# A change to a kernel

A Trainium2 kernel in Tile for eight cores. Each change is traced through the code before it is run; then its result is given, and at the end why.

## The inputs

From the reference program:

~~~python
D_MODEL = 1024
BATCH = 1
SEQ = 256
DEPTH = 2
GRID_W = 64
CTX_LEN = 256
QBLK = 128
EPS = 1e-6
NEG_INF = -1e30
ROPE_DIM = 64
ROPE_BASE = 10000.0
N_MOD = 9
FFN_DIM = 2816
FFN_RES = 0.5
N_BRANCH = 3
DIFF_D = 64
DIFF_HEADS = D_MODEL // (2 * DIFF_D)
DIFF_V = 2 * DIFF_D
WIN_HEAD_DIM = 64
WIN_Q_HEADS = D_MODEL // WIN_HEAD_DIM
WIN_KV_HEADS = WIN_Q_HEADS // 4
WIN_GROUP = WIN_Q_HEADS // WIN_KV_HEADS
WINDOW = 128
WIN_SCALE = WIN_HEAD_DIM ** -0.5
MLA_HEADS = D_MODEL // 128
MLA_Q_RANK = 384
MLA_KV_RANK = 256
MLA_NOPE = 128
MLA_ROPE = ROPE_DIM
MLA_V = 128
MLA_SCALE = (MLA_NOPE + MLA_ROPE) ** -0.5
MIX_SPLITS = (
    DIFF_HEADS * 2 * DIFF_D,
    DIFF_HEADS * 2 * DIFF_D,
    DIFF_HEADS * DIFF_V,
    WIN_Q_HEADS * WIN_HEAD_DIM,
    WIN_KV_HEADS * WIN_HEAD_DIM,
    WIN_KV_HEADS * WIN_HEAD_DIM,
    MLA_Q_RANK,
    MLA_KV_RANK,
    MLA_ROPE,
    N_BRANCH * D_MODEL,
)
MIX_IN = sum(MIX_SPLITS)
_drawn_inputs = setup_float32
def setup_float32(seed: int = 0) -> dict:
    key = jax.random.key(0)
    ks = jax.random.split(key, 19)
    nrm = lambda k, shape, scale: scale * jax.random.normal(k, shape, jnp.float32)
    return {
        'x': nrm(ks[0], (BATCH, SEQ, D_MODEL), 1.0),
        'c': nrm(ks[1], (BATCH, D_MODEL), 1.0),
        'ctx': nrm(ks[2], (BATCH, CTX_LEN, D_MODEL), 1.0),
        'c_ctx': nrm(ks[3], (D_MODEL,), 1.0),
        'ada_w': nrm(ks[4], (DEPTH, D_MODEL, N_MOD * D_MODEL), 0.3 * D_MODEL ** -0.5),
        'ada_b': nrm(ks[5], (DEPTH, N_MOD * D_MODEL), 0.02),
        'norm_g': 1.0 + nrm(ks[6], (DEPTH, 6, D_MODEL), 0.02),
        'ffn_w_in': nrm(ks[7], (DEPTH, 2, D_MODEL, 2 * FFN_DIM), D_MODEL ** -0.5),
        'ffn_w_out': nrm(ks[8], (DEPTH, 2, FFN_DIM, D_MODEL), FFN_DIM ** -0.5),
        'mix_w_in': nrm(ks[9], (DEPTH, D_MODEL, MIX_IN), D_MODEL ** -0.5),
        'diff_lambda': nrm(ks[10], (DEPTH, 4, DIFF_D), 0.1),
        'diff_subln_g': 1.0 + nrm(ks[11], (DEPTH, DIFF_V), 0.02),
        'win_sink': nrm(ks[12], (DEPTH, WIN_Q_HEADS), 0.5),
        'mla_q_norm_g': 1.0 + nrm(ks[13], (DEPTH, MLA_Q_RANK), 0.02),
        'mla_kv_norm_g': 1.0 + nrm(ks[14], (DEPTH, MLA_KV_RANK), 0.02),
        'mla_w_uq': nrm(ks[15], (DEPTH, MLA_Q_RANK, MLA_HEADS * (MLA_NOPE + MLA_ROPE)), MLA_Q_RANK ** -0.5),
        'mla_w_ukv': nrm(ks[16], (DEPTH, MLA_KV_RANK, MLA_HEADS * (MLA_NOPE + MLA_V)), MLA_KV_RANK ** -0.5),
        'branch_w': nrm(ks[17], (DEPTH, N_BRANCH, D_MODEL, D_MODEL), D_MODEL ** -0.5),
        'mix_w_out': nrm(ks[18], (DEPTH, D_MODEL, D_MODEL), D_MODEL ** -0.5),
    }
def setup_float32(seed=0):
    import zlib
    import numpy as np
    out = dict(_drawn_inputs(seed))
    spreads = {}
    factors = {'norm_g': 5.389,
     'diff_lambda': 5.383,
     'diff_subln_g': 8.0,
     'win_sink': 8.0,
     'mla_q_norm_g': 8.0,
     'mla_kv_norm_g': 8.0}
    for name, (base, spread) in spreads.items():
        noise = np.random.default_rng([zlib.crc32(name.encode()), seed]).standard_normal(out[name].shape)
        drawn = base * np.exp(spread * noise) if base else spread * noise
        out[name] = jnp.asarray(drawn.astype(out[name].dtype))
    for name, factor in factors.items():
        out[name] = (out[name] * factor).astype(out[name].dtype)
    return out
def setup_inputs():
    return {k: jnp.asarray(v).astype(jnp.bfloat16) for k, v in setup_float32(0).items()}
~~~

## The kernel

This version passes the check below. Parts that the changes do not touch are left out, as marked.

~~~python
import math
import numpy as np
import concourse.bass as bass
from concourse import mybir
BF = mybir.dt.bfloat16
F16 = mybir.dt.float16
F32 = mybir.dt.float32
AF = mybir.ActivationFunctionType
ALU = mybir.AluOpType
AX = mybir.AxisListType
ALL = ("core_a", "core_b", "hbm")
NCORE = 8
G8 = [list(range(8))]
D = 1024
KB = 8
EPS = 1e-6
FF = 352
MT = [(0, 128), (128, 128), (256, 96)]
def input_shard_spec():
    return {
        "x": (None, ALL, None),
        "ctx": (None, ALL, None),
        "mla_w_uq": (None, None, ALL),
        "mla_w_ukv": (None, None, ALL),
        "branch_w": (None, None, None, ALL),
    }
# ... lines 27 to 46 left out
SWAP = [i ^ 16 for i in range(32)]
def kernel(tc, ins, outs):
    nc = tc.nc
    from contextlib import ExitStack
    with ExitStack() as st:
        _body(tc, nc, ins, outs[0], st)
def _body(tc, nc, ins, out, st):
    V, S, GP = nc.vector, nc.scalar, nc.gpsimd
    def nosync(after, before):
        tc.add_manual_dep(
            after.ins, before.ins.name,
            mybir.DependencyInfo(mybir.DependencyClass.NoSync, mybir.DependencyReason.DATA), reason="order")
# ... lines 59 to 61 left out
        def _chain(cls, i):
            if cls.last is not None:
                nosync(i, cls.last)
            cls.last = i
            return i
        @classmethod
        def matmul(cls, *a, **k):
            return cls._chain(nc.tensor.matmul(*a, **k))
        @classmethod
        def transpose(cls, *a, **k):
            return cls._chain(nc.tensor.transpose(*a, **k))
    PE.last = None
    class After:
        def __init__(self, eng, ins):
            self.eng, self.first = eng, ins
        def __getattr__(self, name):
            def f(*a, **k):
                i = getattr(self.eng, name)(*a, **k)
                nosync(i, self.first)
                return i
            return f
# ... lines 83 to 88 left out
    tmp = st.enter_context(tc.sbuf_pool(name="tmp", bufs=2))
    pbig = st.enter_context(tc.psum_pool(name="pbig", bufs=4))
    ppj = st.enter_context(tc.psum_pool(name="ppj", bufs=2))
    ptp = st.enter_context(tc.psum_pool(name="ptp", bufs=1))
    pu = st.enter_context(tc.psum_pool(name="pu", bufs=1))
    sy = nc.sync
    sm0 = cst.tile([16, 128], BF, name="sm0")
    sy.dma_start(out=sm0[0:8, :], in_=ins["c"].rearrange("o (k p) -> (o k) p", p=128))
    idf = cst.tile([128, 128], F32, name="idf")
    S.dma_start(out=idf[:], in_=nc.inline_tensor(ident_np, name="c_ident")[:, :])
    S.dma_start(out=sm0[8:16, :], in_=ins["c_ctx"].rearrange("(k p) -> k p", p=128))
    xin = tmp.tile([64, D], BF, name="xin", tag="rpa2", bufs=1)
    S.dma_start(out=xin[0:32, :], in_=ins["x"][0, :, :])
    S.dma_start(out=xin[32:64, :], in_=ins["ctx"][0, :, :])
    S.preload_act_table_set("natural_log_exp_and_others")
    sm1 = cst.tile([96, 128], BF, name="sm1")
    sm2 = cst.tile([18, 128], BF, name="sm2")
    sm3 = cst.tile([12, 128], BF, name="sm3")
# ... lines 107 to 110 left out
    def wdma(o, i):
        ins_ = sy.dma_start(out=o, in_=i)
        if gate[0] is not None:
            tc.add_manual_dep(
                ins_.ins, gate[0].ins.name,
                mybir.DependencyInfo(mybir.DependencyClass.Sync, mybir.DependencyReason.DATA), reason="weight gate")
            gate[0] = None
        if len(whist) >= depth[0]:
            tc.add_manual_dep(
                ins_.ins, whist[-depth[0]].ins.name,
                mybir.DependencyInfo(mybir.DependencyClass.Sync, mybir.DependencyReason.DATA), reason="weight pacing")
        whist.append(ins_)
    def wdma_k(t, src, parts=2):
        n = 8 // parts
        for h in range(parts):
            wdma(t[:, n * h : n * h + n, :], src[:, n * h : n * h + n, :])
    def load_ada(l, b0, n, t):
        src = ins["ada_w"][l].rearrange("(k p) n -> p k n", p=128)
        wdma_k(t, src[:, :, bass.ds(pid * (n * 128) + b0 * 128, n * 128)], parts=2 if n < 6 else 4 if n < 9 else 8)
    ada0 = wp.tile([128, KB * 1216], BF, name="ada0", tag="wmix")
# ... lines 131 to 133 left out
    def load_bias(l, b0, n, r0):
        sy.dma_start(
            out=sm2[r0 : r0 + n, :],
            in_=ins["ada_b"][l, bass.ds(pid * (n * 128) + b0 * 128, n * 128)].rearrange("(i p) -> i p", p=128),
        )
# ... lines 139 to 141 left out
    S.dma_start(out=sm1[:], in_=ins["norm_g"].rearrange("l s (k p) -> (l s k) p", p=128))
    def load_ffn(l, f):
        n = 4 if (l, f) == (0, 0) else 2
        win = wp.tile([128, KB, 2, FF], BF, name=f"win{l}{f}", tag="win")
        src = ins["ffn_w_in"][l, f].rearrange("(k p) (h j) -> p k h j", p=128, h=2)
        for h in range(2):
            wdma_k(win[:, :, h, :], src[:, :, h, bass.ds(pid * FF, FF)], n)
        if (l, f) == (1, 1):
            return win, None
        wout = wp.tile([128, 3, D], BF, name=f"wout{l}{f}", tag="wout")
        for k, (m0, M) in enumerate(MT):
            wdma(wout[0:M, k, :], ins["ffn_w_out"][l, f, bass.ds(pid * FF + m0, M), :])
        return win, wout
    wlast = {}
    def load_last_pair(t, r):
        src = ins["ffn_w_out"][1, 1, r * FF : r * FF + 256, :]
        wdma(t, src.rearrange("(k p) n -> p k n", p=128))
        wlast[r, 0], wlast[r, 1] = t[:, 0, :], t[:, 1, :]
    def load_last_rest(t, r):
        wdma(t[0:96, :], ins["ffn_w_out"][1, 1, r * FF + 256 : r * FF + 352, :])
        wlast[r, 2] = t[0:96, :]
    def load_last_a():
        t = wp.tile([128, KB * 1216], BF, name="wlast_m", tag="wmix")[:, 0 : 9 * D].rearrange("p (k n) -> p k n", k=9)
        for r in range(4):
            load_last_pair(t[:, 2 * r : 2 * r + 2, :], r)
        load_last_rest(t[:, 8, :], 0)
    def load_last_b():
        depth[0] = 3
        for i in range(2):
            t = wp.tile([128, 3, D], BF, name=f"wlast_o{i}", tag="wout")
            load_last_pair(t[:, 0:2, :], 4 + i)
            load_last_rest(t[:, 2, :], 1 + i)
        t = wp.tile([128, KB, 2, FF], BF, name="wlast_i", tag="win")
        t = t[:].rearrange("p k h j -> p (k h j)")[:, 0 : 5 * D].rearrange("p (k n) -> p k n", k=5)
        load_last_pair(t[:, 0:2, :], 6)
        y = ap_.tile([128, 2, D], BF, name="wlast_y", tag="Y1", bufs=1)
# ... lines 178 to 180 left out
        y = ap_.tile([128, 2, D], BF, name="wlast_p", tag="P1", bufs=1)
# ... lines 182 to 189 left out
    cosT = cst.tile([128, 256], F32, name="cosT")
    wdma(o=cosT[:], i=nc.inline_tensor(cos_np, name="c_cos")[:, :])
    sinT = cst.tile([128, 256], F32, name="sinT")
    wdma(o=sinT[:], i=nc.inline_tensor(sin_np, name="c_sin")[:, :])
    maskT = cst.tile([128, 2, 128], F32, name="maskT")
    wdma(o=maskT[:], i=nc.inline_tensor(mask_np, name="c_mask")[:, :, :])
    oneh = cst.tile([128, 8], F32, name="oneh")
# ... lines 197 to 200 left out
    dl = cst.tile([128, 512], BF, name="dl")
    wdma(o=dl[:], i=ins["diff_lambda"].rearrange("l a d -> (l a d)").partition_broadcast(128))
    sink = cst.tile([128, 2, 2], BF, name="sink")
    for l in range(2):
        wdma(o=sink[:, l, :], i=ins["win_sink"][l, bass.ds(pid * 2, 2)].partition_broadcast(128))
    NW = 1216
    def load_mix(l):
        w = wp.tile([128, KB, NW], BF, name=f"wmix{l}", tag="wmix")
        src = ins["mix_w_in"][l].rearrange("(k p) n -> p k n", p=128)
        def ld(dst, width, base, off):
            wdma_k(w[:, :, dst : dst + width], src[:, :, bass.ds(off + base, width)])
# ... lines 212 to 219 left out
        uq = wp.tile([128, 3, 192], BF, name=f"uq{l}", tag="uq")
        wdma(uq[:], ins["mla_w_uq"][l].rearrange("(k p) n -> p k n", p=128))
        ukv = wp.tile([128, 2, 256], BF, name=f"ukv{l}", tag="ukv")
# ... lines 223 to 226 left out
    def load_mix2(l):
        bw = wp.tile([128, 3, KB, 128], BF, name=f"bw{l}", tag="bw", bufs=1)
        for b in range(3):
            wdma_k(bw[:, b, :, :], ins["branch_w"][l, b].rearrange("(k p) n -> p k n", p=128))
        wo = wp.tile([128, KB, D], BF, name=f"wo{l}", tag="wo", bufs=1)
        wdma_k(wo[:], ins["mix_w_out"][l].rearrange("(k p) n -> p k n", p=128), 4)
        return bw, wo
# ... lines 234 to 236 left out
    def batch_b():
        depth[0] = 2
        mixw2[0] = load_mix2(0)
        ffn_w[0, 1] = load_ffn(0, 1)
        adaw[1] = wp.tile([128, KB * 1216], BF, name="ada1", tag="wmix")[:, 0 : KB * 1152].rearrange(
            "p (k n) -> p k n", k=KB)
        load_ada(1, 0, 9, adaw[1])
        ffn_w[1, 0] = load_ffn(1, 0)
        depth[0] = 1
        mixw[1] = load_mix(1)
        depth[0] = 2
        load_last_a()
    def batch_c():
        mixw2[1] = load_mix2(1)
        ffn_w[1, 1] = load_ffn(1, 1)
    identh = cst.tile([128, 128], F16, name="identh")
    V.tensor_copy(identh[:], idf[:])
    identb = cst.tile([128, 128], BF, name="identb")
    V.tensor_copy(identb[:], idf[:])
    onesb = cst.tile([128, 128], BF, name="onesb")
    V.memset(onesb[:], 1.0)
    onesd = cst.tile([128, 128], BF, name="onesd")
    V.memset(onesd[:], 1.0 / D)
    onesf = cst.tile([128, 128], F32, name="onesf")
    V.memset(onesf[:], 1.0)
    p0 = ptp.tile([128, 16], BF, name="p0", tag="tp")
    PE.transpose(p0[:], sm0[:], identb[0:16, 0:16])
    cT = p0[:].rearrange("p (s k) -> p s k", s=2)
    th = tmp.tile([128, 2, KB], F32, name="th_c", tag="thc")
# ... lines 266 to 269 left out
    sc = tmp.tile([128, 2, KB], F32, name="sc", tag="scc")
    silu = cst.tile([128, 2, 2, KB], F16, name="silu")
# ... lines 272 to 275 left out
    def exchange(dst, src, stream, **kind):
        n0 = len(nc.cur_bb.bb.instructions)
        def new():
            return [
                i for i in nc.cur_bb.bb.instructions[n0:]
                if isinstance(i, mybir.InstRemoteDMABroadcastHostgenTriggerAnt)]
        with tc.collective(replica_groups=G8, shared_outs=[dst], sems=1, stream=stream) as cc:
            ready = new()
            if len(triggers) >= 2:
                for i in ready:
                    tc.add_manual_dep(
# ... lines 287 to 292 left out
    def ag(dst, src, pat="R p f -> S p R f", stream=None):
        exchange(dst, src, stream, repeat=pat)
    def a2a(dst, src, pat="R p S f -> S p R f", stream=None):
        exchange(dst, src, stream, rearrange=pat)
    mods = {}
    def ada_part(l, adat, m0, n, r0, pe_after=None, v_after=None):
        ps = ppj.tile([128, n, 4], F32, name=f"ada_ps{l}{m0}", tag="pj")
# ... lines 300 to 307 left out
        own = cst.tile([128, n, 2], F32, name=f"own{l}{m0}")
        hi = tmp.tile([128, n, 2], F32, name=f"adhi{l}{m0}", tag=f"adhi{m0}")
# ... lines 310 to 314 left out
        g = cst.tile([128, n * KB, 2], F32, name=f"mods{l}{m0}")
# ... lines 316 to 319 left out
    def mk_coef(l, which, parts="AG"):
        shift, scale, gate = 3 * which, 3 * which + 1, 3 * which + 2
        if "A" in parts:
            A = cst.tile([128, KB, 2], F32, name=f"A{l}{which}")
            V.scalar_tensor_tensor(
                A[:], mods[l, scale], 1.0,
                nT[:, l, 2 * which, :].unsqueeze(2).to_broadcast([128, KB, 2]), ALU.add, ALU.mult)
            coef[l, which] = (A, mods[l, shift], None)
        if "G" in parts:
            Gt = cst.tile([128, KB, 2], F32, name=f"G{l}{which}")
            V.scalar_tensor_tensor(
                Gt[:], mods[l, gate], 1.0 if which == 1 else 0.5,
                nT[:, l, 2 * which + 1, :].unsqueeze(2).to_broadcast([128, KB, 2]), ALU.mult, ALU.mult)
            coef[l, which] = coef[l, which][0:2] + (Gt,)
    epsT = cst.tile([128, 1], F32, name="epsT")
    V.memset(epsT[:], EPS)
    def rsqrt(src, shape, name):
        v = tmp.tile(shape, F32, name=name + "v", tag=f"rv{shape[1:]}")
        S.activation(v[:], src, AF.Ln, bias=epsT[:])
        r = tmp.tile(shape, F32, name=name + "r", tag=f"rr{shape[1:]}")
        S.activation(r[:], v[:], AF.Exp, scale=-0.5)
        return r
    def bc_t(a):
        return a.unsqueeze(2).to_broadcast([128, KB, 32])
    def bc_k(a):
        return a.unsqueeze(1).to_broadcast([128, KB, 32])
    def sumsq(src, nm):
        sq = tmp.tile([128, KB, 32], BF, name=nm + "sq", tag="sq")
        S.activation(sq[:], src, AF.Square)
        return sq
    def sumsq_mm(sq, nm):
        ps = ppj.tile([128, 32], F32, name=nm + "ss", tag="pj")
        for k in range(KB):
            PE.matmul(ps[:], lhsT=onesd[:], rhs=sq[:, k, :], start=(k == 0), stop=(k == KB - 1))
        return ps
    xres = {}
    hg_op = []
    def pre_norm(s, l, which, nm):
        xr = xres[s]
        sq = sumsq(xr[:], nm + "p")
        A, Sh, _ = coef[l, which]
        xa = tmp.tile([128, KB, 32], F32, name=nm + "xa", tag="xa")
        hg_op.append(V.tensor_tensor(xa[:], xr[:], bc_t(A[:, :, s]), ALU.mult))
        yield
        ss = sumsq_mm(sq, nm + "p")
        rs = rsqrt(ss[:], [128, 32], nm + "pr")
        V.tensor_tensor(xa[:], xa[:], bc_k(rs[:]), ALU.mult)
        hg_op.append(hgather(s, xa, Sh, nm))
    def hgather(s, xa, Sh, nm):
        g = ap_.tile([128, KB, 256], F16, name=nm + "hg", tag=f"hg{s}", bufs=1)
        hm = tmp.tile([128, KB, 32], F16, name=nm + "hm", tag="hm")
        gs = g[:].rearrange("p k (r t) -> p k r t", r=8)
        n = KB if s == 1 else 4
        for h in range(0, KB, n):
            k = slice(h, h + n)
            i = V.tensor_tensor(
                hm[:, k, :], xa[:, k, :], Sh[:, k, s].unsqueeze(2).to_broadcast([128, n, 32]), ALU.add)
            ag(gs[:, k], hm[:, k, :], "R p k t -> S p k R t", stream=f"g{s}{h}")
        hg[s] = g
        return i
    def post_norm(s, l, which, P, nm):
        if which == 1:
            Y = tmp.tile([128, 8, 32], F16, name=nm + "Y", tag=f"Mg{s}", bufs=1)
            a2a(Y[:], P[:].rearrange("p (s t) -> p s t", s=8), stream=f"y{s}")
            yield
            ps = ppj.tile([128, KB, 32], F32, name=nm + "ys", tag="pj")
# ... lines 386 to 390 left out
        else:
            Y = ap_.tile([128, 8, 256], F16, name=nm + "Y", tag=f"Y{s}", bufs=1)
            a2a(Y[:], P[:].rearrange("p s k t -> p s (k t)"), stream=f"y{s}")
            yield
            ps = ppj.tile([128, KB, 32], F32, name=nm + "ys", tag="pj")
# ... lines 396 to 401 left out
        yg = tmp.tile([128, KB, 32], F32, name=nm + "yg", tag="xa")
# ... lines 403 to 407 left out
        xn = ap_.tile([128, KB, 32], F32, name=nm + "xn", tag=f"xres{s}", bufs=2)
        V.tensor_tensor(xn[:], yg[:], xres[s][:], ALU.add)
        xres[s] = xn
    def post_pre(s, l, which, P, nm, nxt):
        yield from post_norm(s, l, which, P, nm)
        if nxt is not None:
            yield from pre_norm(s, l if nxt else l + 1, nxt, nm + "n")
    def run(g):
        for _ in g:
            pass
    def step(g, n=1):
        for _ in range(n):
            next(g, None)
    def evac_partial(psy, P, j):
        o = P[:, :, 2 * j : 2 * j + 2, :].rearrange("p s k t -> p k s t")
        i = psy[:].rearrange("p k (s t) -> p k s t", s=8)
        if j % 2 == 1:
            S.activation(o, i, AF.Copy)
        else:
            V.tensor_copy(o, i)
    class Ffn:
        def __init__(self, s, l, f, nm):
            self.s, self.nm = s, nm
            self.win, self.wout = ffn_w[l, f]
            self.z = tmp.tile([128, 3, 256], F16, name=nm + "z", tag=f"z{s}", bufs=1)
        def up(self, hg, mi):
            m0, M = MT[mi]
            nm = self.nm
            pa = ppj.tile([128, 256], F32, name=nm + f"a{mi}", tag="pj")
            pb = pbig.tile([128, 256], F32, name=nm + f"b{mi}", tag="big")
            for h, ps in ((0, pa), (1, pb)):
# ... lines 439 to 442 left out
                if h == 0:
                    a = tmp.tile([128, 256], F32, name=nm + f"ca{mi}", tag="ffa")
                    V.tensor_scalar(a[0:M, :], pa[0:M, :], -44.0, None, ALU.max)
                    e = tmp.tile([128, 256], F32, name=nm + f"e{mi}", tag="ffe")
                    S.activation(e[0:M, :], a[0:M, :], AF.Exp, scale=-1.0)
                    S.activation(e[0:M, :], e[0:M, :], AF.Ln, bias=1.0)
                    S.activation(e[0:M, :], e[0:M, :], AF.Exp, scale=-1.0)
                    yield
            V.tensor_tensor(a[0:M, :], a[0:M, :], pb[0:M, :], ALU.mult)
            self.v = V.tensor_tensor(self.z[0:M, mi, :], e[0:M, :], a[0:M, :], ALU.mult)
        def down(self):
            nm = self.nm
            P = self.P = ap_.tile([128, 8, KB, 32], F16, name=nm + "P", tag=f"P{self.s}", bufs=1)
            psy = []
            def mms(j, i, kt):
                mb = 2 * j + i
                K = MT[kt][1]
                PE.matmul(
                    psy[j][:, i, :], lhsT=self.wout[0:K, kt, mb * 128 : mb * 128 + 128], rhs=self.z[0:K, kt, :],
                    start=(kt == 0), stop=(kt == 2))
            def begin(j):
                psy.append(pbig.tile([128, 2, 256], F32, name=nm + f"y{j}", tag="big"))
                mms(j, 0, 0)
                mms(j, 0, 1)
            for j in range(3):
                begin(j)
            yield
            for j in range(4):
                if j == 3:
                    begin(j)
                mms(j, 0, 2)
                for kt in range(3):
                    mms(j, 1, kt)
                evac_partial(psy[j], P, j)
                yield
    def rope(dst, src, cs, sn, P, n, nm):
        c_ = cs.unsqueeze(1).to_broadcast([P, n, 256])
        s_ = sn.unsqueeze(1).to_broadcast([P, n, 256])
        sh = tmp.tile([128, n, 256], F32, name=nm + "sh", tag=f"rsh{n}", bufs=1)
        V.stream_shuffle(sh[0:P].rearrange("p n t -> p (n t)"), src.rearrange("p n t -> p (n t)"), SWAP)
        a = tmp.tile([128, n, 256], F32, name=nm + "ra", tag=f"rpa{n}", bufs=1)
        V.tensor_tensor(a[0:P], src, c_, ALU.mult)
        V.tensor_tensor(sh[0:P], sh[0:P], s_, ALU.mult)
        V.tensor_tensor(dst, a[0:P], sh[0:P], ALU.add)
    SC = 0.125
    MSC = (192.0) ** -0.5
    def mix(l, prev):
        last = l == 1
        w, uq, ukv = mixw[l]
        nm = f"m{l}"
        qs = [0] if last else [0, 1]
        def proj_to(o, s, c0, M=128):
            for k in range(KB):
                i = PE.matmul(o, lhsT=w[:, k, c0 : c0 + M], rhs=hg[s][:, k, :], start=(k == 0), stop=(k == KB - 1))
            return i
        def proj(s, c0, tagn):
            ps = ppj.tile([128, 256], F32, name=nm + tagn, tag="pj")
            proj_to(ps[:], s, c0)
            return ps
        L = {}
        after_dve = []
        def latent(s):
            ps = ppj.tile([128, 256], F32, name=nm + f"lat{s}", tag="pj")
            first = proj_to(ps[:], s, 512)
            if s == 0:
                gate[0] = first
                (batch_c if last else batch_b)()
            LPf = tmp.tile([128, 130], F32, name=nm + f"LP{s}", tag="LP")
            LP = LPf[:].bitcast(F16)
            sq = tmp.tile([128, 256], BF, name=nm + f"lsq{s}", tag="lsq")
            S.activation(sq[:], ps[:], AF.Square)
            yield
            pss = ppj.tile([128, 2], F32, name=nm + f"lss{s}", tag="pj")
            for tb in range(2):
                PE.matmul(pss[:, tb : tb + 1], lhsT=sq[:, tb * 128 : tb * 128 + 128], rhs=onesb[:, 0:1], start=True, stop=True)
            V.tensor_copy(LPf[:, 128:130], pss[:])
            if s == 0:
                rope(LP[:, 0:256].unsqueeze(1), ps[:].unsqueeze(1), cosL[:, l, :], sinL[:], 128, 1, nm + "lr")
            else:
                S.activation(LP[:, 0:256], ps[:], AF.Copy, scale=gown[:, l : l + 1])
            Lg = ap_.tile([128, 8, 130], F32, name=nm + f"L{s}", tag=f"L{s}", bufs=1)
            ag(Lg[:], LPf[:], stream="m")
            L[s] = (Lg[:].bitcast(F16), Lg[:, :, 128:130])
        DKQ = ap_.tile([128, 4, 256], F16, name=nm + "DKQ", tag="DKQ")
        WKQ = ap_.tile([128, 4, 256], F16, name=nm + "WKQ", tag="WKQ")
        KN = ap_.tile([128, 512], F16, name=nm + "KN", tag="KN")
        VD = ap_.tile([128, 4, 192], F16, name=nm + "VD", tag="VD")
        VM = ap_.tile([128, 4, 128], F16, name=nm + "VM", tag="VM")
        QN, QR, TG = {}, {}, {}
        def qk(s, T, cq, ck, tagn):
            ps = pbig.tile([128, 2, 256], F32, name=nm + tagn + str(s), tag="big")
            if s == 0:
                proj_to(ps[:, 0, :], 0, cq)
                proj_to(ps[:, 1, :], 0, ck)
                yield
                nonlocal V
                if after_dve:
                    V = After(nc.vector, after_dve[0])
                rope(T[:, 0:2, :], ps[:], cosT[:], sinT[:], 128, 2, nm + tagn)
                V = nc.vector
            else:
                proj_to(ps[:, 0, :], 1, ck)
                if 1 in qs:
                    proj_to(ps[:, 1, :], 1, cq)
                    S.activation(T[:, 2:4, :], ps[:], AF.Copy)
                else:
                    S.activation(T[:, 2, :], ps[:, 0, :], AF.Copy)
                yield
        def vals(s, tb):
            pv = ppj.tile([128, 256], F32, name=nm + f"v{s}{tb}", tag="pj")
            for k in range(KB):
                PE.matmul(
                    pv[:, 0:192], lhsT=hg[s][:, k, tb * 128 : tb * 128 + 128], rhs=w[:, k, 1024:1216],
                    start=(k == 0), stop=(k == KB - 1))
            S.activation(VD[:, 2 * s + tb, :], pv[:, 0:192], AF.Copy)
        def gate_(s, b):
            if b == 0:
                TG[s] = ap_.tile([128, 3, 256], F32, name=nm + f"TG{s}", tag=f"TG{s}")
            ps = proj(s, 640 + b * 128, f"g{s}{b}")
            a = TG[s][:, b, :]
            V.tensor_scalar(a, ps[:], -44.0, None, ALU.max)
            S.activation(a, a, AF.Exp, scale=-1.0)
            S.activation(a, a, AF.Ln, bias=1.0)
            S.activation(a, a, AF.Exp, scale=-1.0)
        rsq = {}
        pin, pin_act = [], []
        def mla_up(s):
            Lg, stat = L[s]
            sv = tmp.tile([128, 2, 2], F32, name=nm + f"sv{s}", tag="sv")
            i = V.tensor_tensor(sv[:, 0, :], stat[:, 0, :], stat[:, 1, :], ALU.add)
            if s == 0:
                nosync(i, hg_op[-1])
            V.tensor_tensor(sv[:, 1, :], stat[:, 3, :], stat[:, 4, :], ALU.add)
            V.tensor_tensor(sv[:, 0, :], sv[:, 0, :], stat[:, 2, :], ALU.add)
            pin.append(V.tensor_scalar(sv[:, 0, :], sv[:, 0, :], 256.0 / 384.0, None, ALU.mult))
            rs = tmp.tile([128, 4], F32, name=nm + f"lrs{s}", tag="lrs")
            S.activation(sv[:], sv[:], AF.Ln, bias=epsT[:], scale=1.0 / 256.0)
            pin_act.append(S.activation(rs[:], sv[:].rearrange("p a b -> p (a b)"), AF.Exp, scale=-0.5))
            if s in qs:
                rq = tmp.tile([128, 2], F32, name=nm + f"rq{s}", tag="rq")
                V.tensor_scalar(rq[:], rs[:, 0:2], MSC, None, ALU.mult)
                rsq[s] = rq
            dg = tmp.tile([128, 2, 128], F32, name=nm + f"dg{s}", tag="dg", bufs=1)
            i = V.tensor_tensor(
                dg[:], idf[:].unsqueeze(1).to_broadcast([128, 2, 128]),
                rs[:, 2:4].unsqueeze(2).to_broadcast([128, 2, 128]), ALU.mult)
            if s == 0:
                after_dve[:] = [i]
            yield
            psb = ppj.tile([128, 256], F32, name=nm + f"psb{s}", tag="pj")
            PE.matmul(psb[:], lhsT=onesf[:], rhs=dg[:].rearrange("p a b -> p (a b)"), start=True, stop=True)
            rb = tmp.tile([128, 256], F32, name=nm + f"rb{s}", tag="rb")
            V.tensor_copy(rb[:], psb[:])
            yield
            ps = ppj.tile([128, 256], F32, name=nm + f"kn{s}", tag="pj")
            for k in range(2):
                PE.matmul(ps[:], lhsT=ukv[:, k, 0:128], rhs=Lg[:, 3 + k, 0:256], start=(k == 0), stop=(k == 1))
            V.tensor_tensor(KN[:, s * 256 : s * 256 + 256], ps[:], rb[:], ALU.mult)
            if s in qs:
                yield
                ps = ppj.tile([128, 256], F32, name=nm + f"qr{s}", tag="pj")
                for k in range(3):
                    PE.matmul(ps[0:64, :], lhsT=uq[:, k, 128:192], rhs=Lg[:, k, 0:256], start=(k == 0), stop=(k == 2))
                QR[s] = ap_.tile([64, 256], F16, name=nm + f"QR{s}", tag=f"QR{s}")
                if s == 0:
                    rope(QR[s][:].unsqueeze(1), ps[0:64, :].unsqueeze(1), cosT[0:64, :], sinT[0:64, :], 64, 1, nm + "qrr")
                else:
                    S.activation(QR[s][:], ps[0:64, :], AF.Copy)
                yield
                ps = ppj.tile([128, 256], F32, name=nm + f"qn{s}", tag="pj")
                for k in range(3):
                    PE.matmul(ps[:], lhsT=uq[:, k, 0:128], rhs=Lg[:, k, 0:256], start=(k == 0), stop=(k == 2))
                QN[s] = ap_.tile([128, 256], F16, name=nm + f"QN{s}", tag=f"QN{s}")
                S.activation(QN[s][:], ps[:], AF.Copy)
            for tb in range(2):
                yield
                pv = ppj.tile([128, 256], F32, name=nm + f"vm{s}{tb}", tag="pj")
                for k in range(2):
                    PE.matmul(
                        pv[:, 0:128], lhsT=Lg[:, 3 + k, tb * 128 : tb * 128 + 128], rhs=ukv[:, k, 128:256],
                        start=(k == 0), stop=(k == 1))
                S.activation(VM[:, 2 * s + tb, :], pv[:, 0:128], AF.Copy, scale=rs[:, 2 + tb : 3 + tb])
        Yg = {}
        class Pair:
            def __init__(self, s, emits, scale, un, sink=False, light=False):
                self.light = light
                self.s, self.un, self.nk = s, un, 512 if s == 0 else 256
                nk = self.nk
                mx = tmp.tile([128, 2], F32, name=un + "mx", tag="mx", bufs=4)
                pss = []
                for c in range(2):
                    pss.append(pbig.tile([128, 512], F32, name=un + f"S{c}", tag="big"))
                rest = [emits[c](pss[c]) for c in range(2)]
                for c in range(2):
                    ps = pss[c]
                    if rest[c] is not None:
                        rest[c]()
                    i = V.reduce_max(mx[:, c : c + 1], ps[:, 0:nk], AX.X, negate=True)
                    while pin:
                        nosync(i, pin.pop())
                nb_ = tmp.tile([128, 2], F32, name=un + "nb", tag="nb", bufs=4)
                den = tmp.tile([128, 2], F32, name=un + "den", tag="den", bufs=4)
                sc = [scale, scale]
                if sink:
                    V.scalar_tensor_tensor(nb_[:], mx[:], scale, sinkn[:, l, :], ALU.mult, ALU.min)
                elif isinstance(scale, float):
                    V.tensor_scalar(nb_[:], mx[:], scale, None, ALU.mult)
                else:
                    V.tensor_tensor(nb_[:], mx[:], scale[:], ALU.mult)
                    sc = [scale[:, 0:1], scale[:, 1:2]]
                self.Pt = []
                for c in range(2):
                    Pt = tmp.tile([128, 512], F16, name=un + f"P{c}", tag="Pt", bufs=4)
                    i = S.activation(
                        Pt[:, 0:nk], pss[c][:, 0:nk], AF.Exp, bias=nb_[:, c : c + 1], scale=sc[c],
                        accum_out=den[:, c : c + 1])
                    while pin_act:
                        nosync(i, pin_act.pop())
                    self.Pt.append(Pt)
                if sink:
                    es = tmp.tile([128, 2], F32, name=un + "es", tag="es", bufs=2)
                    V.tensor_tensor(es[:], nb_[:], sinkf[:, l, :], ALU.add)
                    S.activation(es[:], es[:], AF.Exp)
                    V.tensor_tensor(den[:], den[:], es[:], ALU.add)
                self.rc = tmp.tile([128, 2], F32, name=un + "rc", tag="rc", bufs=4)
                V.reciprocal(self.rc[:], den[:])
            def turn(self):
                nb = self.nk // 128
                pT = ptp.tile([128, 2, 4, 128], F16, name=self.un + "pT", tag="tp")
                self.PT = []
                for c in range(2):
                    for b in range(nb):
                        PE.transpose(pT[:, c, b, :], self.Pt[c][:, b * 128 : b * 128 + 128], identh[:])
                for c in range(2):
                    T = tmp.tile([128, 4, 128], F16, name=self.un + f"PT{c}", tag="PT", bufs=4)
                    if c == 0 or self.light:
                        V.tensor_copy(T[:, 0:nb, :], pT[:, c, 0:nb, :])
                    else:
                        S.activation(T[:, 0:nb, :], pT[:, c, 0:nb, :], AF.Copy)
                    self.PT.append(T)
            def pv(self, c, U, Vt):
                nb = self.nk // 128
                b0 = 0 if self.s == 0 else 2
                for b in range(nb):
                    PE.matmul(U, lhsT=self.PT[c][:, b, :], rhs=Vt(b0 + b), start=(b == 0), stop=(b == nb - 1))
        def kq(s, T, r0, qb):
            q = T[r0 : r0 + 64, 0 if s == 0 else 3, qb * 128 : qb * 128 + 128]
            k = T[r0 : r0 + 64, 1:3, :] if s == 0 else T[r0 : r0 + 64, 2, :]
            return q, k.rearrange("p a t -> p (a t)") if s == 0 else k
        def gather(s, b, yh, gain=None):
            un = nm + f"y{s}{b}"
            pt = ppj.tile([128, 2, 128], F16, name=un + "yt", tag="pj")
            for qb in range(2):
                PE.transpose(pt[:, qb, :], yh[:, qb, :], identh[:])
            pay = tmp.tile([128, 256], F16, name=un + "pay", tag="pay")
            src = pt[:].rearrange("p a b -> p (a b)")
            if gain is None:
                S.activation(pay[:], src, AF.Copy)
            else:
                S.activation(pay[:], src, AF.Copy, scale=gain)
            Yt = ap_.tile([128, 8, 256], F16, name=nm + f"Yg{s}{b}", tag=["Y", "P", "hg"][b] + str(s), bufs=1)
            ag(Yt[:], pay[:], stream=f"h{s}{b}")
            Yg[s, b] = Yt
        class Diff:
            b = 0
            def __init__(self, s):
                self.s = s
                self.p = {}
                self.nq = 2
            def scores(self, qb):
                def emit(c):
                    def f(ps):
                        q, k = kq(self.s, DKQ, 64 * c, qb)
                        PE.matmul(ps[:, 0 : 512 if self.s == 0 else 256], lhsT=q, rhs=k, start=True, stop=True)
                    return f
                if qb == 0:
                    s = self.s
                    self.yu = tmp.tile([128, 2, 128], F32, name=nm + f"yu{s}", tag="yu")
                    self.ssq = tmp.tile([128, 2], F32, name=nm + f"ssq{s}", tag="ssq")
                self.p[qb] = Pair(self.s, [emit(0), emit(1)], SC, nm + f"d{self.s}{qb}")
                rc = self.p[qb].rc
                V.tensor_tensor(rc[:, 1:2], rc[:, 1:2], nlam[:, l : l + 1], ALU.mult)
            def turn(self, qb):
                self.p[qb].turn()
            def values(self, qb):
                if qb == 0:
                    self.U = pu.tile([128, 2, 2, 128], F32, name=nm + f"dU{self.s}", tag="u")
                U, yu, rc = self.U, self.yu, self.p[qb].rc
                for c in range(2):
                    self.p[qb].pv(c, U[:, qb, c, :], lambda b: VD[:, b, 0:128])
                V.tensor_scalar(yu[:, qb, :], U[:, qb, 0, :], rc[:, 0:1], None, ALU.mult)
                V.scalar_tensor_tensor(yu[:, qb, :], U[:, qb, 1, :], rc[:, 1:2], yu[:, qb, :], ALU.mult, ALU.add)
                jk = tmp.tile([128, 128], BF, name=nm + f"jk{self.s}{qb}", tag="jk")
                S.activation(jk[:], yu[:, qb, :], AF.Square, accum_out=self.ssq[:, qb : qb + 1])
                if qb == 1:
                    s = self.s
                    rs = tmp.tile([128, 2], F32, name=nm + f"drs{s}", tag="drs")
                    S.activation(rs[:], self.ssq[:], AF.Ln, bias=epsT[:], scale=1.0 / 128)
                    S.activation(rs[:], rs[:], AF.Exp, scale=-0.5)
                    self.yh = tmp.tile([128, 2, 128], F16, name=nm + f"yh{s}", tag="yh")
                    V.tensor_tensor(self.yh[:], yu[:], rs[:].unsqueeze(2).to_broadcast([128, 2, 128]), ALU.mult)
            def done(self):
                gather(self.s, 0, self.yh, sg[:, l : l + 1])
        class Win(Diff):
            b = 1
            def scores(self, qb):
                def emit(c):
                    def f(ps):
                        s = self.s
                        q, k = kq(s, WKQ, 64 * c, qb)
                        PE.matmul(ps[:, 0 : 512 if s == 0 else 256], lhsT=q, rhs=k, start=True, stop=(s == 1))
                        if s == 0:
                            o = 128 - qb * 128
                            return lambda: PE.matmul(
                                ps[:, o : o + 128], lhsT=identb[:], rhs=maskb[:, qb, :], start=False, stop=True)
                    return f
                self.p[qb] = Pair(self.s, [emit(0), emit(1)], SC, nm + f"w{self.s}{qb}", sink=True, light=True)
            def values(self, qb):
                s = self.s
                if qb == 0:
                    self.U = pu.tile([128, 2, 2, 64], F32, name=nm + f"wU{s}", tag="u")
                    self.yh = tmp.tile([128, 2, 2, 64], F16, name=nm + f"wyh{s}", tag="yh")
                for c in range(2):
                    self.p[qb].pv(c, self.U[:, qb, c, :], lambda b: VD[:, b, 128:192])
                V.tensor_tensor(
                    self.yh[:, qb], self.U[:, qb], self.p[qb].rc[:].unsqueeze(2).to_broadcast([128, 2, 64]), ALU.mult)
            def done(self):
                gather(self.s, 1, self.yh[:].rearrange("p a h d -> p a (h d)"))
        class Mla(Diff):
            b = 2
            def __init__(self, s):
                super().__init__(s)
                self.nq = 1
            def scores(self, _):
                s = self.s
                def emit(qb):
# ... lines 779 to 781 left out
                            PE.matmul(ps[:, 0:512], lhsT=QN[s][:, q0 : q0 + 128], rhs=KN[:, 0:512], start=True, stop=False)
                            for s2_ in range(2):
                                PE.matmul(
                                    ps[:, s2_ * 256 : s2_ * 256 + 256], lhsT=QR[s][:, q0 : q0 + 128],
                                    rhs=L[s2_][0][0:64, 5, 0:256], start=False, stop=(s2_ == 1))
                        else:
                            PE.matmul(ps[:, 0:256], lhsT=QN[s][:, q0 : q0 + 128], rhs=KN[:, 256:512], start=True, stop=False)
                            PE.matmul(
                                ps[:, 0:256], lhsT=QR[s][:, q0 : q0 + 128], rhs=L[1][0][0:64, 5, 0:256],
                                start=False, stop=True)
                    return f
                self.p[0] = Pair(s, [emit(0), emit(1)], rsq[s], nm + f"c{s}", light=True)
            def values(self, _):
                s = self.s
                U = pu.tile([128, 2, 128], F32, name=nm + f"cU{s}", tag="u")
                self.yh = tmp.tile([128, 2, 128], F16, name=nm + f"cyh{s}", tag="yh")
                for qb in range(2):
                    self.p[0].pv(qb, U[:, qb, :], lambda b: VM[:, b, :])
                rc = self.p[0].rc
                V.tensor_tensor(self.yh[:], U[:], rc[:].unsqueeze(2).to_broadcast([128, 2, 128]), ALU.mult)
            def done(self):
                gather(self.s, 2, self.yh)
        mg = {}
        def branch(s, b):
            bw, _ = mixw2[l]
            if b == 0:
                mg[s] = tmp.tile([128, 256], F32, name=nm + f"mg{s}", tag="mg")
            ps = ppj.tile([128, 256], F32, name=nm + f"br{s}{b}", tag="pj")
            for k in range(KB):
                PE.matmul(ps[:], lhsT=bw[:, b, k, :], rhs=Yg[s, b][:, k, :], start=(k == 0), stop=(k == KB - 1))
            if b == 0:
                V.tensor_tensor(mg[s][:], TG[s][:, b, :], ps[:], ALU.mult)
            else:
                t = tmp.tile([128, 256], F32, name=nm + f"mt{s}{b}", tag="mt")
                V.tensor_tensor(t[:], TG[s][:, b, :], ps[:], ALU.mult)
                o = mg[s]
                if b == 2:
                    o = tmp.tile([128, 256], F16, name=nm + f"mh{s}", tag="mh")
                V.tensor_tensor(o[:], mg[s][:], t[:], ALU.add)
                mg[s] = o if b == 2 else mg[s]
        up = {s: mla_up(s) for s in range(2)}
        lat = {s: latent(s) for s in range(2)}
        qkg = {("k", s): qk(s, DKQ, 0, 128, "dk") for s in range(2)}
        qkg.update({("w", s): qk(s, WKQ, 256, 384, "wk") for s in range(2)})
        unit = {}
        for s in qs:
            unit["D", s], unit["W", s], unit["M", s] = Diff(s), Win(s), Mla(s)
        post = {}
        def do(tok):
            c, a = tok[0], [int(x) for x in tok[1:] if x.isdigit()]
            if c == "P":
                step(prev)
                after_dve[:] = [hg_op[-1]]
            elif c == "l":
                step(lat[a[0]])
            elif c == "k":
                step(qkg["k", a[0]])
            elif c == "w":
                step(qkg["w", a[0]])
            elif c == "v":
                vals(a[0], a[1])
            elif c == "g":
                gate_(a[0], a[1])
            elif c == "u":
                step(up[a[0]])
            elif c == "b":
                branch(a[0], a[1])
            elif c == "x":
                if a[0] not in post:
                    post[a[0]] = post_pre(a[0], l, 1, mg[a[0]], f"l{l}pm{a[0]}", 2)
                step(post[a[0]])
            elif c == "L":
                load_last_b()
            elif c == "a":
                ada_part(1, adaw[1], 0, 9, 9)
            else:
                u = unit[tok[1], a[0]]
                if c == "E":
                    u.done()
                else:
                    {"A": u.scores, "B": u.turn, "C": u.values}[c](*a[1:])
        for tok in (ORDER1 if last else ORDER0).split():
            do(tok)
        if last:
            run(post[0])
            return None
        for q in range(3):
            mk_coef(1, q)
        return post[1]
    START = """
        l0 k0 P l0 v00 P k0 v01 w0 P u0 w0 g00 g01 u0 u0 u0 u0 u0 u0 k1 l1
    """
    ORDER0 = START + """
        AD00 v10 l1 w1 AD01 v11 BD00 u1 AW00 CD00 BD01 u1 u1 AW01 CD01 BW00 g02 u1 u1 AM00 CW00 ED0 BW01 u1 u1
        CW01 AD10 BM00 EW0 AD11 CM00 EM0 b00 BD10 AW10 g10 b01 CD10 BD11 b02 x0 AW11 g11 CD11 BW10 x0 ED1 AM10
        CW10 x0 BW11 CW11 x0 BM10 EW1 g12 CM10 EM1 a b10 b11 b12 x1
    """
    ORDER1 = START + """
        AD00 v10 l1 w1 AD01 v11 BD00 u1 AW00 CD00 BD01 u1 u1 AW01 L CD01 BW00 u1 u1 AM00 CW00 ED0 BW01 g02
        CW01 BM00 EW0 CM00 b00 EM0 b01 b02 x0
    """
    def ffn_stage(l, f, which, nxt, nm, prev=None):
        F = {s: Ffn(s, l, f, nm + str(s)) for s in range(2)}
        for mi in range(3):
            run(F[0].up(hg[0], mi))
            if prev is not None:
                step(prev)
        if prev is not None:
            run(prev)
        d = F[0].down()
        step(d)
        first = (l, f) == (0, 0)
        u = F[1].up(hg[1], 0)
        if first:
            step(u)
        run(d)
        p0 = post_pre(0, l, which, F[0].P, nm + "p0", nxt)
        step(p0)
        run(u)
        run(F[1].up(hg[1], 1))
        if first:
            ada_part(0, ada0b, 2, 7, 2)
            mk_coef(0, 0, "G")
        step(p0)
        u = F[1].up(hg[1], 2)
        step(u)
        if first:
            mk_coef(0, 1)
            mk_coef(0, 2)
        step(p0)
        step(u)
        d = F[1].down()
        step(d)
        run(p0)
        if first:
            late_consts(hg_op[-1])
        run(d)
        p1 = post_pre(1, l, which, F[1].P, nm + "p1", nxt)
        step(p1)
        return p1
    def warm(n):
        ps = pu.tile([128, 512], F32, name=f"warm{n}", tag="u")
        for i in range(n):
            PE.matmul(ps[:, 0:256], lhsT=identh[:], rhs=warmh[:], start=True, stop=True)
    warmh = cst.tile([128, 256], F16, name="warmh")
    GP.memset(warmh[:], 0.0)
    hg = {}
    xhat = {}
    def start_x():
        for h in range(2):
            pt = pbig.tile([128, 4, 64], BF, name=f"xt{h}", tag="big")
            for k in range(4):
                kk = h * 4 + k
                PE.transpose(pt[:, k, :], xin[:, kk * 128 : kk * 128 + 128], identb[0:64, 0:64])
            for s in range(2):
                V.tensor_copy(xres[s][:, 4 * h : 4 * h + 4, :], pt[:, :, 32 * s : 32 * s + 32])
    for s in range(2):
        xres[s] = ap_.tile([128, KB, 32], F32, name=f"xr0{s}", tag=f"xres{s}", bufs=2)
    start_x()
    p2 = pbig.tile([128, 18], BF, name="p2", tag="big")
    PE.transpose(p2[:], sm2[:], identb[0:18, 0:18])
    s2 = cst.tile([128, 18], F32, name="s2")
    V.tensor_copy(s2[:], p2[:])
    ada_part(0, ada0a, 0, 2, 0)
    p1 = pbig.tile([128, 96], BF, name="p1", tag="big")
    PE.transpose(p1[:], sm1[:], identb[0:96, 0:96])
    nT = cst.tile([128, 2, 6, KB], F32, name="nT")
    V.tensor_copy(nT[:].rearrange("p l s k -> p (l s k)"), p1[:])
    iss = {s: sumsq_mm(sumsq(xres[s][:], f"i{s}"), f"i{s}") for s in range(2)}
    def start_hat(s):
        rs = rsqrt(iss[s][:], [128, 32], f"i{s}")
        xhat[s] = tmp.tile([128, KB, 32], F32, name=f"xhat{s}", tag="xa")
        return V.tensor_tensor(xhat[s][:], xres[s][:], bc_k(rs[:]), ALU.mult)
    start_hat(0)
    mk_coef(0, 0, "A")
    started = None
    for s in range(2):
        if s == 1:
            nosync(start_hat(1), started)
        A, Sh, _ = coef[0, 0]
        V.tensor_tensor(xhat[s][:], xhat[s][:], bc_t(A[:, :, s]), ALU.mult)
        started = hgather(s, xhat[s], Sh, f"i{s}")
    warm(19)
    cosL = sinL = gown = nlam = sinkf = sinkn = sg = maskb = None
    def late_consts(after):
        nonlocal V, cosL, sinL, gown, nlam, sinkf, sinkn, sg, maskb
        V = After(nc.vector, after)
        p3 = pbig.tile([128, 12], BF, name="p3", tag="big")
        PE.transpose(p3[:], sm3[:], identb[0:12, 0:12])
        s3 = cst.tile([128, 12], F32, name="s3")
        V.tensor_copy(s3[:], p3[:])
        maskb = cst.tile([128, 2, 128], BF, name="maskb")
        V.tensor_copy(maskb[:], maskT[:])
        prod = tmp.tile([128, 2, 2, 64], F32, name="prod", tag="rpa1", bufs=1)
        dl5 = dl[:].rearrange("p (l a b d) -> p l a b d", l=2, a=2, b=2)
        V.tensor_tensor(prod[:], dl5[:, :, :, 0, :], dl5[:, :, :, 1, :], ALU.mult)
        lsum = cst.tile([128, 2, 2], F32, name="lsum")
        V.tensor_reduce(lsum[:], prod[:], AX.X, ALU.add)
        lexp = cst.tile([128, 2, 2], F32, name="lexp")
        S.activation(lexp[:], lsum[:], AF.Exp)
        nlam = cst.tile([128, 2], F32, name="nlam")
# ... lines 983 to 986 left out
        sinkf = cst.tile([128, 2, 2], F32, name="sinkf")
        V.tensor_copy(sinkf[:], sink[:])
        sinkn = cst.tile([128, 2, 2], F32, name="sinkn")
        V.tensor_scalar(sinkn[:], sink[:], -1.0, None, ALU.mult)
        gl = cst.tile([128, 2, 8], F32, name="gl")
# ... lines 992 to 995 left out
        gown = cst.tile([128, 2], F32, name="gown")
        V.tensor_reduce(gown[:], gl[:], AX.X, ALU.add)
        sg = cst.tile([128, 2], F32, name="sg")
        for l in range(2):
            V.tensor_scalar(sg[:, l : l + 1], s3[:, l : l + 1], 1.0 - linit[l], None, ALU.mult)
        cosL = cst.tile([128, 2, 256], F32, name="cosL")
# ... lines 1002 to 1004 left out
        sinL = cst.tile([128, 256], F32, name="sinL")
        V.tensor_scalar(sinL[:], sinT[:], oneh[:, 5:6], None, ALU.mult)
        V = nc.vector
# ... lines 1008 to 1012 left out
    xT = ap_.tile([128, D], F32, name="xT", tag="P0", bufs=1)
    for h in range(2):
        pt = pbig.tile([128, 4, 128], F32, name=f"fx{h}", tag="big")
# ... lines 1016 to 1019 left out
    F = Ffn(0, 1, 1, "l1b0")
    Zg = []
    for mi, (m0, M) in enumerate(MT):
        run(F.up(hg[0], mi))
        z = tmp.tile([128, 8, 32], F16, name=f"Zg{mi}", tag=["Mg0", "Mg1", "Zg"][mi], bufs=1)
        a2a(z[0:M], F.z[0:M, mi, :].rearrange("p (s t) -> p s t", s=8), stream=f"z{mi}")
        Zg.append(z)
    ps = ppj.tile([128, KB, 32], F32, name="lastY", tag="pj")
# ... lines 1028 to 1036 left out
    yg = tmp.tile([128, KB, 32], F32, name="lastyg", tag="xa")
    V.tensor_tensor(yg[:], ps[:], bc_t(Gt[:, :, 0]), ALU.mult)
    ss = ppj.tile([128, 1], F32, name="lastss", tag="pj")
    for k in range(KB):
        PE.matmul(ss[0:32, :], lhsT=sq[:, k, :], rhs=onesd[:, 0:1], start=(k == 0), stop=(k == KB - 1))
    rs = tmp.tile([32, 1], F32, name="lastrs")
    S.activation(rs[:], ss[0:32, :], AF.Ln, bias=epsT[0:32, :])
    S.activation(rs[:], rs[:], AF.Exp, scale=-0.5)
    xt = tmp.tile([32, D], BF, name="xt", tag="rsh2", bufs=1)
    Xw = wp.tile([128, KB * 1216], BF, name="Xg", tag="wmix")
    Xg = []
    for h in range(2):
        pt = pbig.tile([128, 4, 128], F32, name=f"ft{h}", tag="big")
# ... lines 1050 to 1062 left out
~~~

## The check

Each version is built for the chip and then run in the instruction-level simulator with its race detector on. The run must end, and the outputs must be finite and agree with the reference within bounds. A version can fail by a data race, a semaphore race, a deadlock, NaN or inf, wrong values, a read of memory that it has not written, or a refusal by the build. The simulator fills memory that was never written with NaN and refuses most reads of bytes that still belong to an earlier tile. Tile gives a tile its slot at its first write; tiles of one tag take their slots in the order in which the code first writes them, while other ready work may be reordered; a deadlock over slots is found when the kernel is built.

## Change 1, to the kernel above

~~~diff
--- before.py
+++ after.py
@@ -530,7 +530,8 @@
         VM = ap_.tile([128, 4, 128], F16, name=nm + "VM", tag="VM")
         QN, QR, TG = {}, {}, {}
         def qk(s, T, cq, ck, tagn):
-            ps = pbig.tile([128, 2, 256], F32, name=nm + tagn + str(s), tag="big")
+            pool, tag = (pbig, "big") if s == 0 else (ppj, "pj")
+            ps = pool.tile([128, 2, 256], F32, name=nm + tagn + str(s), tag=tag)
             if s == 0:
                 proj_to(ps[:, 0, :], 0, cq)
                 proj_to(ps[:, 1, :], 0, ck)
@@ -592,7 +593,7 @@
             psb = ppj.tile([128, 256], F32, name=nm + f"psb{s}", tag="pj")
             PE.matmul(psb[:], lhsT=onesf[:], rhs=dg[:].rearrange("p a b -> p (a b)"), start=True, stop=True)
             rb = tmp.tile([128, 256], F32, name=nm + f"rb{s}", tag="rb")
-            V.tensor_copy(rb[:], psb[:])
+            S.activation(rb[:], psb[:], AF.Copy)
             yield
             ps = ppj.tile([128, 256], F32, name=nm + f"kn{s}", tag="pj")
             for k in range(2):
@@ -675,7 +676,7 @@
                         PE.transpose(pT[:, c, b, :], self.Pt[c][:, b * 128 : b * 128 + 128], identh[:])
                 for c in range(2):
                     T = tmp.tile([128, 4, 128], F16, name=self.un + f"PT{c}", tag="PT", bufs=4)
-                    if c == 0 or self.light:
+                    if c == 0:
                         V.tensor_copy(T[:, 0:nb, :], pT[:, c, 0:nb, :])
                     else:
                         S.activation(T[:, 0:nb, :], pT[:, c, 0:nb, :], AF.Copy)
@@ -869,16 +870,16 @@
             mk_coef(1, q)
         return post[1]
     START = """
-        l0 k0 P l0 v00 P k0 v01 w0 P u0 w0 g00 g01 u0 u0 u0 u0 u0 u0 k1 l1
+        l0 k0 P l0 v00 P k0 v01 w0 P u0 w0 g00 g01 g02 k1 l1
     """
     ORDER0 = START + """
-        AD00 v10 l1 w1 AD01 v11 BD00 u1 AW00 CD00 BD01 u1 u1 AW01 CD01 BW00 g02 u1 u1 AM00 CW00 ED0 BW01 u1 u1
-        CW01 AD10 BM00 EW0 AD11 CM00 EM0 b00 BD10 AW10 g10 b01 CD10 BD11 b02 x0 AW11 g11 CD11 BW10 x0 ED1 AM10
-        CW10 x0 BW11 CW11 x0 BM10 EW1 g12 CM10 EM1 a b10 b11 b12 x1
+        AD00 w1 AD01 l1 u0 v10 u0 BD00 AW00 v11 CD00 u0 BD01 u1 AW01 u0 u0 u0 CD01 u1 BW00 u1 CW00 ED0 AM00 BW01 u1
+        CW01 EW0 u1 BM00 AD10 CM00 EM0 u1 u1 AD11 b00 BD10 AW10 b01 CD10 BD11 b02 x0 AW11 g10 CD11 BW10 AM10 x0 ED1
+        CW10 BW11 g11 x0 CW11 BM10 EW1 x0 g12 CM10 EM1 a b10 b11 b12 x1
     """
     ORDER1 = START + """
-        AD00 v10 l1 w1 AD01 v11 BD00 u1 AW00 CD00 BD01 u1 u1 AW01 L CD01 BW00 u1 u1 AM00 CW00 ED0 BW01 g02
-        CW01 BM00 EW0 CM00 b00 EM0 b01 b02 x0
+        AD00 w1 AD01 l1 u0 v10 u0 BD00 AW00 v11 CD00 u0 BD01 u1 AW01 L u0 u0 u0 CD01 u1 BW00 u1 CW00 ED0 AM00 BW01
+        u1 u1 CW01 EW0 BM00 b00 CM00 EM0 b01 b02 x0
     """
     def ffn_stage(l, f, which, nxt, nm, prev=None):
         F = {s: Ffn(s, l, f, nm + str(s)) for s in range(2)}
~~~

### Trace

1. The diff, hunk by hunk.
 - `qk`: the s=1 score projections move from `pbig` tag "big" (4 slots) to `ppj` tag "pj" (2 slots). The tile stays `[128, 2, 256]` F32, 2048 bytes per partition, one bank.
 - `mla_up`: `rb` is written from `psb` by ScalarE Copy instead of `V.tensor_copy`.
 - `turn`: the second `PT` copy of light pairs moves from VectorE to ScalarE.
 - `START`: six `u0` tokens leave, `g02` enters.
 - `ORDER0` and `ORDER1`: u0, u1, v10, v11, w1, gates, scores and x0 are reordered. Tags touched: pj, big, tp, u, Pt, PT, rc, yh, dg, and the tiles KN, VM, VD, QN, QR, DKQ, WKQ.

2. `qk` hunk: does a pj slot stay held across a yield? For s=1 the two `proj_to` calls and `S.activation(T[:, 2:4, :], ps[:], AF.Copy)` all come before the `yield`, so the slot is freed within one token. In START, `k1 l1`: k1 takes a slot and frees it, and l1's first step takes one for `lat1` and holds it until the second l1. Between the two lie AD00 (big only), w1 (the other pj slot, freed by its copy) and AD01. The second l1 takes `lss1` in that other slot, then reads and frees `lat1`. At most two pj tiles are live, so no cycle forms here.

3. Engine legality of the two moved copies. ScalarE reads PSUM in F32 (`psb`) or F16 (`pT`) and writes SBUF. The Trainium skill's PSUM page allows ScalarE reads of any dtype at element-aligned addresses. `T` is F16 and `rb` is F32, both as before, and their readers wait through Tile's dependencies. Both moves are legal.

4. Step counts of `mla_up`, taken from its yields with s in `qs`:
 - step 1: sv, rs, rq, dg;
 - step 2: psb, rb;
 - step 3: kn, then the write of `KN[:, s*256 : s*256+256]`, ended by the yield under `if s in qs`;
 - step 4: qr, `QR[s]`;
 - step 5: qn, `QN[s]`, ended by the yield at the head of the `tb` loop;
 - step 6: `VM[:, 2*s, :]`;
 - step 7: `VM[:, 2*s+1, :]`.
 So seven steps. With s=1 in layer 1 (`qs = [0]`), steps 4 and 5 vanish, leaving five.

5. u0 in both orders: one in START, then `l1 u0`, `v10 u0`, `CD00 u0`, and `u0 u0 u0` after AW01. That is seven. QR, QN and VM blocks 0 and 1 are all written before CD01, hence before AM00. `dg` (bufs=1): dg0 is read by u0's step 2, and the first u1 comes after the fourth u0. This closes.

6. What a Diff or Win of s=0 needs: `kq` takes `T[.., 1:3, :]`, so slot 2 from k1 and w1. k1 is in START, and w1 precedes AW00. `VD` blocks 0 to 3: v00 and v01 are in START, and v10 and v11 both precede CD00. All are written first.

7. AM00 in ORDER0 reads `KN[:, 0:512]`, which includes the s=1 half, and `L[1]`. The u1 tokens before it are: after BD01 (step 1), after CD01 (step 2), after BW00 (step 3). Step 3 writes `KN[:, 256:512]`, so AM00 has its keys with no step to spare.

8. CM00 in ORDER0: which VM blocks does it read, and are they written? `Mla.values` calls `self.p[0].pv(qb, U[:, qb, :], lambda b: VM[:, b, :])`. In `pv`, s=0 gives `nk` = 512, nb = 4, b0 = 0, so the matmuls read VM blocks 0, 1, 2, 3 for each qb. Blocks 2 and 3 belong to u1's steps 6 and 7.
 The new ORDER0 runs: `BD01 u1` (1), `CD01 u1` (2), `BW00 u1` (3), `BW01 u1` (4), `EW0 u1` (5), `BM00 AD10 CM00 EM0`, then `u1 u1` (6, 7). At CM00 only five steps have run; step 5 ended with `QN[1]`, at the yield before the first vm matmul. `VM[:, 2, :]` and `VM[:, 3, :]` have no writer yet in traced order.
 In the old ORDER0 all seven u1 tokens stood before `CW01 AD10 BM00 EW0 AD11 CM00`, so this is a newly moved read.

9. Can anything rescue it? Tile tracks a read against writes already traced; a write traced later becomes write-after-read, which makes steps 6 and 7 wait for CM00's matmuls. Every schedule therefore reads first. The tile itself has a slot, because u0's steps 6 and 7 wrote blocks 0 and 1. This is layer 0, the first VM tile (`m0VM`), so blocks 2 and 3 hold no earlier data of that tag. Those 512 bytes per partition (2 × 128 × 2) are never written before the read. As the moving operand of an accumulating matmul, they would put NaN in U and then in `yh`, but the read itself comes first.

10. ORDER1: five steps suffice for s=1. The tokens are: after BD01 (1), after CD01 (2), after BW00 (3, KN), and `u1 u1` after BW01 (4 and 5, VM blocks 2 and 3), all before CM00. AM00 follows step 3. Layer 1 is in order; the fault is in layer 0 only.

11. Could the build find a slot deadlock before that? Tags with long lives in ORDER0:
 - `Pt` (4): AD00 and AD01 fill it, BD00 frees two for AW00, BD01 for AW01, BW00 for AM00; BW01 and BM00 come before AD10 and AD11 need four.
 - `PT` (4): each values token follows its turn with at most one other turn between.
 - `rc` (4): D00, D01, W00 are live, CD00 frees one, W01 enters, CD01 and CW00 free two before AM00.
 - `u` (1): the pairs CD00/CD01, CW00/CW01, CM00, then D1, W1, M1 do not interleave.
 - `yh` (2): D0 and W0 are live, ED0 and EW0 pass before CM00; ED1 passes before CW10.
 No cycle in these.

12. `hg` tags: EM0 writes tag "hg0" (bufs=1) after g02, the last traced reader of `hg[0]`, now in START. EM1 follows g10, g11 and g12. `TG` block 2 of s=0 is written before b02, and g10, g11, g12 before b10, b11, b12. In x0, parts of `post_norm` are left out; between its steps g10, ED1, g11 and EW1 each take one pj tile and free it, leaving the other for a held one.

13. The `pin` list: u1's step 1 is now tied to AW01's first `reduce_max` instead of AW00's. The edge points to an earlier instruction that needs only `L[1]`, so it makes no loop.

14. Weighing. The build-time risks (slots, banks, operands) close on the printed lines. What remains is certain on every schedule: in layer 0, CM00 reads VM blocks 2 and 3 ahead of their only writers. The simulator should report a read of unwritten memory at that matmul; NaN in the output would be the consequence and comes later.

Verdict before the run: it reads memory that it has not written, or goes out of bounds (chance of passing: 3 in 100).

### Result

The version read memory that it had not written, or went out of bounds.

~~~text
concourse.bass_interp.WorkerFailure: Worker process crashed during simulation: 1 (exit code 1), 2 (exit code 1), 3 (exit code 1), 4 (exit code 1), 5 (exit code 1), 6 (exit code 1), 7 (exit code 1), 8 (exit code 1)
Worker 1 raised RuntimeError: Attempt to read data for sbuf tensor m0VM_764 (id: 108) accessed memory that's uninitialized
(The other workers' errors are in this exception's `raised`, and on stderr.)
~~~

## Trying a fix

Step 8 of the trace found this fault. The message's `m0VM` is layer 0's `VM` tile: CM00 reads its blocks 2 and 3 while ORDER0 leaves u1's steps 6 and 7 behind it. The repair must place both `u1` tokens ahead of CM00; ORDER1 needs only five and has them.

~~~diff
--- before.py
+++ after.py
@@ -875,5 +875,5 @@
     ORDER0 = START + """
         AD00 w1 AD01 l1 u0 v10 u0 BD00 AW00 v11 CD00 u0 BD01 u1 AW01 u0 u0 u0 CD01 u1 BW00 u1 CW00 ED0 AM00 BW01 u1
-        CW01 EW0 u1 BM00 AD10 CM00 EM0 u1 u1 AD11 b00 BD10 AW10 b01 CD10 BD11 b02 x0 AW11 g10 CD11 BW10 AM10 x0 ED1
+        CW01 EW0 u1 BM00 AD10 u1 u1 CM00 EM0 AD11 b00 BD10 AW10 b01 CD10 BD11 b02 x0 AW11 g10 CD11 BW10 AM10 x0 ED1
         CW10 BW11 g11 x0 CW11 BM10 EW1 x0 g12 CM10 EM1 a b10 b11 b12 x1
     """
~~~

All seven u1 steps now precede CM00, so both `VM` blocks have writers before the four-block matmuls. Each moved step takes one `pj` tile and frees it by its ScalarE copy; no other `pj` tile is held there. The two scores of AD10 hold `big` slots only, and the `Pt` count stays at four. A fault hidden by the crash could still show in the reordered x0 steps, whose `post_norm` lines are partly left out, but that risk looks small. Chance of passing: 90 in 100.

The patched version passed the check.

The pass confirms the cause: with seven `u1` tokens ahead of `CM00`, all four blocks are written before they are read. The patch cures the fault. It gives up only the place after `EM0` that the change chose for those two steps. `ORDER1` needs no mending. The moved copies and the `pj` projections passed together, none tested alone; the patched version was not run on a chip.

## Why change 1 failed

Python call order is the program: Tile holds a read behind writes traced before it, while a write traced later waits for the read as write-after-read. The token strings set that call order. Before the change, all seven `u1` tokens stood ahead of `CM00`, so every block that its matmuls read had a writer.

The results on a chip would be wrong too (not run): layer 0's MLA attention weights of s=0 on the s=1 keys would be multiplied by whatever bytes blocks 2 and 3 hold, and no wait repairs that.

The trace in hindsight. The forecast was right, and step 8 decided it, on the step count of step 4. Recounted against the printed tokens, these hold, as do the 512 bytes per partition of step 9 and the five steps of layer 1 in step 10. Step 12 touched `post_norm`, partly left out, and its claim about held pj tiles rests partly on that. The failing run reached simulation, so no slot cycle stopped its build, as steps 2 and 11 held. The patched version keeps the moved copies and the pj tiles, which supports step 3 in the simulator only.

To carry over. When a token order drives generators step by step, count, for each consumer that moved or whose producer's steps moved, how many steps its producer has taken by then, and compare that with the step that writes every block the consumer reads, including the blocks written by the other stream.
